# A change to a kernel

A Trainium2 kernel in raw Bass. Each change is traced through the code before it is run; then its result is given, and at the end why.

## The inputs

From the reference program:

~~~python
D_MODEL = 1024
BATCH = 1
SEQ = 128
DEPTH = 2
DEC_BATCH = 1
DEC_SEQ = 512
PAST_LEN = 128
GRID_W = 64
NORM_EPS = 1e-6
M_HEADS = 4
M_DH = 128
M_W = M_HEADS * M_DH
M_CHUNK = 64
G_HEADS = 4
G_DH = 128
G_W = G_HEADS * G_DH
G_CHUNK = 64
CONV_K = 5
A_HEADS = 8
A_KV = 2
A_DH = 64
A_GROUP = A_HEADS // A_KV
A_QW = A_HEADS * A_DH
A_KW = A_KV * A_DH
WINDOW = 128
A_BLOCK = 128
W_LEN = A_BLOCK + 2 * WINDOW
A_SCALE = A_DH ** -0.5
ROPE_BASE = 10000.0
P_HEADS = 8
P_NKEYS = 128
P_EXPERTS = P_NKEYS * P_NKEYS
P_DQ = 256
P_TOPK = 16
P_TOKBLOCK = 128
IN_SPLITS = (M_W, M_W, M_W, 2 * M_HEADS, 2 * M_HEADS, M_W,
             3 * G_W, 2 * G_HEADS, 2 * G_HEADS, G_W,
             A_QW, A_KW, A_KW, 3 * D_MODEL)
N_IN = sum(IN_SPLITS)
kernel_name = "hybrid_mlstm_gdn_swa_peer_diffusion_step"
F32 = jnp.float32
~~~

The reference program's inputs, by name, type and shape:

~~~text
x_prompt: float32 [1, 128, 1024]
x_sample: float32 [1, 512, 1024]
state_mlstm_C: float32 [1, 2, 2, 4, 128, 128]
state_mlstm_n: float32 [1, 2, 2, 4, 128]
state_mlstm_m: float32 [1, 2, 2, 4]
state_gdn_S: float32 [1, 2, 2, 4, 128, 128]
cache_attn_k: float32 [1, 2, 128, 2, 64]
cache_attn_v: float32 [1, 2, 128, 2, 64]
c: float32 [1, 1024]
c_ctx: float32 [1024]
ada_w: float32 [2, 1024, 6144]
ada_b: float32 [2, 6144]
norm1_g: float32 [2, 1024]
norm2_g: float32 [2, 1024]
w_in: float32 [2, 1024, 7968]
m_ig_b: float32 [2, 2, 4]
m_fg_b: float32 [2, 2, 4]
m_norm_g: float32 [2, 512]
g_conv_w: float32 [2, 5, 1536]
g_A_log: float32 [2, 2, 4]
g_dt_bias: float32 [2, 2, 4]
g_norm_g: float32 [2, 128]
a_qnorm_g: float32 [2, 64]
a_knorm_g: float32 [2, 64]
a_sink: float32 [2, 8]
w_br_m: float32 [2, 512, 1024]
w_br_g: float32 [2, 512, 1024]
w_br_a: float32 [2, 512, 1024]
w_out: float32 [2, 1024, 1024]
p_wq: float32 [2, 1024, 2048]
p_keys: float32 [2, 8, 2, 128, 128]
p_u: float32 [2, 16384, 1024]
p_v: float32 [2, 16384, 1024]
~~~

## The kernel

This version passes the check below. Parts that the changes do not touch are left out, as marked.

~~~python
import itertools
import math
import numpy as np
import concourse.bass as bass
from concourse import mybir
from contextlib import ExitStack, contextmanager
P = 128
DM = 1024
KD = DM // P
DEPTH = 2
NT = 5
TOK = NT * P
# ... lines 13 to 21 left out
PH, PK, PTOP = 8, 128, 16
# ... lines 23 to 69 left out
    before = np.where(col >= row, 0.0, -BIG)
    after = np.where(col <= row, 0.0, -BIG)
# ... lines 72 to 76 left out
def program(nc, A, outs, scratch):
# ... lines 78 to 84 left out
    mm = nc.tensor.matmul
    tr = nc.tensor.transpose
    ds = bass.ds
    V, S, G = nc.vector, nc.scalar, nc.gpsimd
# ... lines 89 to 93 left out
    with top:
        def sb(scope, name, shape, dt=f32):
            return scope.enter_context(nc.sbuf_tensor(name, shape, dt))
        def sem(name):
            s = stage_scope[-1].enter_context(nc.semaphore(name))
            stage_sems.append(s)
            return s
# ... lines 101 to 114 left out
        pb = [top.enter_context(nc.psum_tensor(f"pb{i}", [P, 512], f32)) for i in range(8)]
        x = sb(top, "x", [P, NT, DM])
        ident = sb(top, "identity", [P, P])[:, :]
# ... lines 118 to 125 left out
        def dram_cols(w, l, o, n):
            return w[l, :, o:o + n].rearrange("(k p) n -> p k n", p=P)
        chain_sem, chain_at = {}, {}
        def chain(name, eng):
            if name not in chain_sem:
                chain_sem[name], chain_at[name] = sem(f"{name}_chain"), 0
            def link(ins):
                chain_at[name] += 1
                ins.then_inc(chain_sem[name], 1)
                eng.wait_ge(chain_sem[name], chain_at[name])
            return link
        with stage():
            s_con = sem("constants_in")
            s_x = sem("x_in")
            s_cd = sem("cond_in")
            s_sil = sem("cond_done")
            s_lb = sem("base_cleared")
            with nc.Block() as block:
                @block.sync
                def _(sp):
                    sp.dma_start(ident[:, :], A["consts"][:, COFF["ident"][0]:COFF["ident"][0] + P]).then_inc(s_con, 16)
# ... lines 147 to 189 left out
        def stage_modulation(l):
            ada_in = [sem(f"ada_in{k}") for k in range(KD)]
            ada_b_in, ada_done, mod_done, mod_out, s_sq, s_ms, s_rt, s_rs = [sem("ada_" + n) for n in (
# ... lines 193 to 249 left out
        def norm_first(l, h, AB, proj_sems, chunks, Wb, Ws, ahead):
            s_in, s_mul, s_h, s_tr, s_evA, s_evV, con_in = [sem("nrm_" + n) for n in ("in", "mul", "h", "tr", "evA", "evV", "con_in")]
            w_in, w_hi, w_lo = proj_sems[0], proj_sems[1], proj_sems[2]
            with nc.Block() as block:
                @block.sync
                def _(sp):
# ... lines 256 to 259 left out
                    sp.dma_start(Wb[0][:, :, :], dram_cols(w, l, o, CW)).then_inc(w_in[0], 16)
# ... lines 261 to 263 left out
                    sp.dma_start(Wb[1][:, :, :], dram_cols(w, l, o, CW)).then_inc(w_in[1], 16)
# ... lines 265 to 271 left out
                def _(act):
                    act.wait_ge(w_in[0], 16)
                    S.activation(Ws[0][0][:, :, :], Wb[0][:, :, :], ACT.Copy).then_inc(w_hi, 1)
                    for t in range(NT):
                        for j in range(2):
                            act.wait_ge(s_tr, 2 * t + j + 1)
                            S.activation(hS[0][:, 4 * j:4 * j + 4, t * P:(t + 1) * P], v4(pb[2 * (t % 2) + j][:, :]), ACT.Copy).then_inc(s_evA, 1)
# ... lines 279 to 303 left out
        def gate_rows(l, scope, rowbuf):
            (r_w, r_wz, r_wc, r_clr, r_small, r_p1, r_p2, r_absz, r_exp, r_one, r_ln, r_ea, r_sg, r_mm, r_em, r_ai0, r_ai,
             r_wk0, r_wk, r_dsel, r_dec, r_tr, r_col, r_mout) = [sem("row_" + n) for n in (
# ... lines 307 to 319 left out
            def sync(sp):
                for j, o in enumerate((O_MI, O_GA)):
                    sp.dma_start(w16[:, j, :, :], dram_cols(A["w_in"], l, o, 16)).then_inc(r_w, 16)
# ... lines 323 to 357 left out
            def tensor_at(pe, i):
                if i == 0:
                    pe.wait_ge(r_wc, 16)
                    for j, (w, done) in enumerate(((w1, r_p1), (w2, r_p2))):
                        for k2, (o, n) in enumerate(HALVES):
                            product(pb[4 + 2 * j + k2][:, 0:n], lambda a, k: w[a][:, k, :], lambda a, k: hS[a][:, k, o:o + n], KD).then_inc(done, 1)
                elif i == 16:
                    pe.wait_ge(r_dsel, 1)
                    mm(pb[4][:, 0:80], ones, dsel[:, :, :].rearrange("p c r -> p (c r)"), start=True, stop=True).then_inc(r_dec, 1)
# ... lines 367 to 376 left out
            def scalar(act, i):
# ... lines 378 to 380 left out
                elif i == 4:
                    act.wait_ge(r_absz, 1)
                    S.activation(e_, e_, ACT.Exp, scale=-1.0).then_inc(r_exp, 1)
# ... lines 384 to 390 left out
                elif i == 11:
# ... lines 392 to 395 left out
                    S.activation(EM, m_, ACT.Exp, scale=-1.0).then_inc(r_em, 1)
# ... lines 397 to 457 left out
        def project_sems(name):
            return [sem(f"{name}_w_in{i}") for i in range(3)], *[sem(f"{name}_{n}") for n in ("w_hi", "w_lo", "product", "evac_act", "evac_dve")]
        def project(name, chunks, jobs, beside=None, nb=8, begun=None):
# ... lines 461 to 465 left out
            def run(l, Wb, Ws):
                n_raw = len(Wb)
                with nc.Block() as block:
                    @block.sync
                    def _(sp):
                        if "sync" in beside:
                            beside["sync"](sp)
                        for n, (w, o) in enumerate(chunks):
# ... lines 474 to 477 left out
                            sp.dma_start(Wb[n % n_raw][:, :, :], dram_cols(w, l, o, CW)).then_inc(in_[n % n_raw], 16)
# ... lines 479 to 506 left out
                    def _(act):
                        def weights_hi(n):
# ... lines 509 to 511 left out
                            S.activation(Ws[n % 2][0][:, :, :], Wb[n % n_raw][:, :, :], ACT.Copy).then_inc(hi, 1)
# ... lines 513 to 538 left out
        def stage_mlstm(l):
            ada_in = [sem(f"ada_in{b}") for b in range(4)]
            ada_b_in, ada_done, ada_sum, ada_gain, ada_out = [sem("ada_" + n) for n in ("bias_in", "product", "bias_added", "gained", "out")]
            (m_st_in, m_zero, m_kt, m_ktev, m_D, m_KQ, m_dm, m_E, m_S, m_inter, m_is, m_intra, m_num, m_kw, m_upd, m_C, m_out, m_O) = [
                sem("m_" + n) for n in ("state_in", "zeroed", "k_transposed", "k_tokens", "D", "KQ", "masked", "E", "S", "inter",
                                        "inter_scaled", "intra", "num", "k_weighted", "update", "C", "state_out", "O")]
            with ExitStack() as st:
# ... lines 546 to 568 left out
                with ExitStack() as sc:
# ... lines 570 to 587 left out
                    with nc.Block() as block:
# ... lines 589 to 698 left out
                        def _(act):
                            for t in range(NT):
                                act.wait_ge(m_kt, t + 1)
                                S.activation(kt[:, t, :, :], v4(pb[6 + t % 2][:, :]), ACT.Copy).then_inc(m_ktev, 1)
                            for p in range(NT):
# ... lines 704 to 706 left out
                                for d in range(2):
# ... lines 708 to 711 left out
                                    for h in range(4):
                                        last = S.activation(num[d][:, h, :], hp(bN[d][h // 2])[:, h % 2, :], ACT.Copy,
                                                            scale=cols[:, c, 0, 8 * d + h:8 * d + h + 1])
# ... lines 715 to 767 left out
        def finish_mixer(which, l, O, gate, gain, width):
            s_in, s_gg, s_sq, s_ms, s_rt, s_y, s_tr, s_ev = [sem(f"fin_{n}") for n in (
                "gain_in", "gate_gained", "squared", "mean_square", "root", "gated", "transposed", "evac")]
            with ExitStack() as st:
# ... lines 772 to 775 left out
                with nc.Block() as block:
# ... lines 777 to 780 left out
                    def _(act):
# ... lines 782 to 785 left out
                        for t in range(NT):
                            act.wait_ge(s_tr, t + 1)
                            S.activation(yT[which][:, :, t * P:(t + 1) * P], v4(pb[t % 2][:, :]), ACT.Copy).then_inc(s_ev, 1)
# ... lines 789 to 825 left out
        def stage_attention(l):
            (a_small, a_ctx, a_sq, a_ms, a_rt, a_nrm, a_rp, a_kv, a_dup, a_trq, a_evq, a_trk, a_evk, a_sc, a_msk, a_nm, a_df, a_ex, a_es, a_pt,
             a_pe, a_pv, a_o, a_ot, a_oe) = [sem("a_" + n) for n in (
# ... lines 829 to 831 left out
            with ExitStack() as st:
# ... lines 833 to 848 left out
                with nc.Block() as block:
# ... lines 850 to 864 left out
                    def _(act):
# ... lines 866 to 871 left out
                        for t in range(NT):
                            act.wait_ge(a_trq, t + 1)
                            S.activation(qT[:, :, t * P:(t + 1) * P], v4(pb[t % 2][:, :]), ACT.Copy).then_inc(a_evq, 1)
# ... lines 875 to 930 left out
                with ExitStack() as sc_:
# ... lines 932 to 940 left out
                    with nc.Block() as block:
                        @block.tensor
                        def _(pe):
                            def scores(t):
                                for h in range(AH):
                                    i = 8 * t + h
                                    if i >= 4:
                                        pe.wait_ge(a_msk, i - 3)
                                    r = slice(64 * (h % 2), 64 * (h % 2) + 64)
                                    q = qT[r, h // 2, t * P:(t + 1) * P]
                                    last = mm(pb[i % 4][:, 0:nloc[t]], q, kT[r, h // 4, lo[t] * P:(hi[t] + 1) * P], start=True, stop=True)
                                    if t:
                                        last = mm(pb[i % 4][:, nloc[t]:nk[t]], q, kT[r, h // 4, TOK:TOK + P], start=True, stop=True)
                                    last.then_inc(a_sc, 1)
# ... lines 955 to 1031 left out
                        def _(act):
                            for t in range(NT):
# ... lines 1034 to 1040 left out
                                for h in range(AH):
# ... lines 1042 to 1045 left out
                                    S.activation(pT[:, h % 2, 0:nk[t]], pb[4 + h % 2][:, 0:nk[t]], ACT.Copy).then_inc(a_pe, 1)
# ... lines 1047 to 1050 left out
        def stage_deltanet(l):
            (g_cw, g_cwt, g_cwe, g_pad, g_eps, g_cv, g_si, g_sq, g_ss, g_sr, g_ri, g_rb, g_nr, g_ktr, g_kte, g_vte,
             g_bai, g_sp) = [sem("g_" + n) for n in (
                "conv_w_in", "conv_w_transposed", "conv_w_evac", "pads_zeroed", "eps_set", "conv", "silu", "squared", "square_sum", "root",
                "inverse_norm", "inverse_norm_spread", "normed", "kv_transposed", "k_evac", "v_evac", "beta_decay", "spread_set")]
            (g_st_in, g_zero, g_D, g_KK, g_dm, g_E, g_QE, g_ket, g_A, g_at, g_atc, g_T, g_atm, g_X, g_Xc, g_Y, g_kb, g_W, g_Wc, g_vn, g_vnc,
             g_in, g_inc, g_it, g_O, g_up, g_S, g_out) = [sem("g_" + n) for n in (
# ... lines 1058 to 1060 left out
            with ExitStack() as st:
# ... lines 1062 to 1116 left out
                with ExitStack() as cst:
                    sq = sb(cst, "g_sq", [P, 2, TOK])
                    root = sb(cst, "g_root", [8, TOK])
                    coef = sb(cst, "g_coef", [8, 2])
                    pick = sb(cst, "g_pick", [P, 15])
                    spread = sb(cst, "g_spread", [8, 8, P])
                    with nc.Block() as block:
                        @block.gpsimd
                        def _(pool):
# ... lines 1126 to 1129 left out
                            G.memset(coef[0:4, 0:1], float(DH)).then_inc(g_eps, 1)
                            G.memset(coef[0:4, 1:2], DH * EPS).then_inc(g_eps, 1)
                            G.memset(pick[:, 7:8], 1.0).then_inc(g_eps, 1)
                        @block.scalar
                        def _(act):
# ... lines 1135 to 1141 left out
                            S.activation(root[:, P:TOK], pb[1][0:8, :], ACT.Sqrt, scale=coef[:, 0:1], bias=coef[:, 1:2]).then_inc(g_sr, 1)
                            for i in range(NT):
                                act.wait_ge(g_ktr, i + 1)
                                S.activation(vt[:, i, :], pb[6 + i % 2][:, :], ACT.Copy).then_inc(g_vte, 1)
                        @block.vector
                        def _(dve):
                            V.tensor_copy(spread[:, :, :], ident[0:8, 0:8, None].to_broadcast([8, 8, P])).then_inc(g_sp, 1)
# ... lines 1149 to 1158 left out
                        def _(pe):
                            pe.wait_ge(g_eps, 3)
                            for c in range(8):
                                pe.wait_ge(g_sq, c + 1)
                                mm(pb[0][0:8, 0:P], pick[:, 7 - c:15 - c], sq[:, c % 2, 0:P], start=(c == 0), stop=(c == 7))
                                mm(pb[1][0:8, :], pick[:, 7 - c:15 - c], sq[:, c % 2, P:TOK], start=(c == 0), stop=(c == 7)).then_inc(g_ss, 1)
                            for i in range(2 * NT):
                                t, o = i % NT, (8, 4)[i // NT]
                                if i == NT:
                                    pe.wait_ge(g_sp, 1)
                                    pe.wait_ge(g_ri, 1)
                                    for c in range(8):
# ... lines 1171 to 1173 left out
                                        mm(pb[3 + 2 * (c % 2)][:, :], spread[:, c, :], root[:, P:TOK],
# ... lines 1175 to 1178 left out
                                elif i >= 2:
                                    pe.wait_ge(g_vte, i - 1)
                                for h in range(4):
                                    last = tr(pb[6 + i % 2][:, h * P:(h + 1) * P], qkv[:, o + h, t * P:(t + 1) * P], ident)
# ... lines 1183 to 1188 left out
                with ExitStack() as sc:
                    buf = lambda n: [sb(sc, f"g_{n}{d}", [P, 512]) for d in both]
                    EX, AM, AtW, Tv, Tt, QE, kb, vb, kd, it = [buf(n) for n in ("EX", "AM", "AtW", "Tv", "Tt", "QE", "kb", "vb", "kd", "it")]
# ... lines 1192 to 1197 left out
                    with nc.Block() as block:
# ... lines 1199 to 1207 left out
                        def _(pool):
# ... lines 1209 to 1213 left out
                            for p in range(NT):
                                for d in both:
# ... lines 1216 to 1221 left out
                                    G.tensor_tensor(v4(vb[d][:, :]), v3, cols[:, c, 3, r:r + 4, None].to_broadcast([P, 4, DH]), ALU.mult)
# ... lines 1223 to 1233 left out
                        def _(pe):
                            pe.wait_ge(g_zero, 1)
                            for p in range(NT):
                                for d in both:
# ... lines 1238 to 1242 left out
                                    mm(B[0][:, :], betar[r, sl(c)], sel[r, :, :].rearrange("p h s -> p (h s)"), start=True, stop=False)
                                    for h in range(4):
                                        last = mm(B[0][:, sl(h)], sel[r, h, :], alpha[r, sl(c)], start=False, stop=(h == 3))
# ... lines 1246 to 1249 left out
                                    for h in range(4):
                                        mm(B[1][:, sl(h)], kT(h, c), kT(h, c), start=True, stop=True)
                                        last = mm(B[2][:, sl(h)], kT(h, c), qT(h, c), start=True, stop=True)
                                    last.then_inc(g_KK, 1)
                                for d in both:
# ... lines 1255 to 1258 left out
                                    for h in range(4):
                                        last = tr(B[3][:, sl(h)], Tv[d][:, sl(h)], ident)
                                    last.then_inc(g_ket, 1)
                                for d in both:
                                    u, B = 2 * p + d, bk[d]
                                    pe.wait_ge(g_A, u + 1)
                                    for h in range(4):
                                        last = tr(B[0][:, sl(h)], AM[d][:, sl(h)], ident)
                                    last.then_inc(g_at, 1)
                                for j in range(1, NLEV):
                                    for d in both:
# ... lines 1270 to 1273 left out
                                        for h in range(4):
                                            last = mm(B[1][:, sl(h)], AM[d][:, sl(h)], Tv[d][:, sl(h)], start=True, stop=True)
                                        last.then_inc(g_X, 1)
                                    for d in both:
# ... lines 1278 to 1280 left out
                                        for h in range(4):
                                            if j < NLEV - 1:
                                                mm(B[2][:, sl(h)], Tt[d][:, sl(h)], EX[d][:, sl(h)], start=True, stop=True)
                                            last = mm(B[3][:, sl(h)], EX[d][:, sl(h)], Tt[d][:, sl(h)], start=True, stop=True)
                                        last.then_inc(g_Y, 1)
                                for d in both:
# ... lines 1287 to 1289 left out
                                    for h in range(4):
                                        last = mm(B[1][:, sl(h)], kb[d][:, sl(h)], Tt[d][:, sl(h)], start=True, stop=True)
# ... lines 1292 to 1294 left out
                                for d in both:
                                    u, c, B = 2 * p + d, tile(d, p), bk[d]
                                    Sd = St[min(p, 1)][d]
                                    for h in range(4):
                                        last = mm(B[0][:, sl(h)], qT(h, c), Sd[:, sl(h)], start=True, stop=True)
                                    last.then_inc(g_in, 1)
                                    pe.wait_ge(g_Wc, u + 1)
                                    for h in range(4):
                                        mm(B[2][:, sl(h)], Tt[d][:, sl(h)], vb[d][:, sl(h)], start=True, stop=False)
                                        last = mm(B[2][:, sl(h)], AtW[d][:, sl(h)], Sd[:, sl(h)], start=False, stop=True)
                                    last.then_inc(g_vn, 1)
                                for d in both:
                                    u, B = 2 * p + d, bk[d]
                                    pe.wait_ge(g_vnc, u + 1)
                                    for h in range(4):
                                        last = mm(B[3][:, sl(h)], QE[d][:, sl(h)], Tv[d][:, sl(h)], start=True, stop=True)
                                    last.then_inc(g_it, 1)
                                    for h in range(4):
                                        last = mm(B[1][:, sl(h)], kd[d][:, sl(h)], Tv[d][:, sl(h)], start=True, stop=True)
                                    last.then_inc(g_up, 1)
                        @block.scalar
                        def _(act):
                            for p in range(NT):
# ... lines 1318 to 1320 left out
                                for d in both:
                                    act.wait_ge(g_at, 2 * p + d + 1)
                                    S.activation(AtW[d][:, :], bk[d][0][:, :], ACT.Copy).then_inc(g_atc, 1)
                                for j in range(1, NLEV):
                                    for d in both:
                                        act.wait_ge(g_X, 12 * p + 2 * (j - 1) + d + 1)
                                        S.activation(EX[d][:, :], bk[d][1][:, :], ACT.Copy).then_inc(g_Xc, 1)
                                for d in both:
                                    u, c, B = 2 * p + d, tile(d, p), bk[d]
                                    act.wait_ge(g_W, u + 1)
                                    S.activation(AtW[d][:, :], B[1][:, :], ACT.Copy, scale=-1.0).then_inc(g_Wc, 1)
                                for d in both:
# ... lines 1333 to 1336 left out
                                    for h in range(4):
                                        last = S.activation(it[d][:, sl(h)], B[0][:, sl(h)], ACT.Copy, scale=cols[:, c, 0, 8 * d + 4 + h:8 * d + 5 + h])
                                    last.then_inc(g_inc, 1)
                        @block.vector
                        def _(dve):
                            link = chain("dve", dve)
                            for p in range(NT):
# ... lines 1344 to 1359 left out
                                for d in both:
# ... lines 1361 to 1363 left out
                                    link(V.tensor_tensor(v4(Tv[d][:, :]), bc(ident), v4(Tv[d][:, :]), ALU.subtract))
                                    dve.wait_ge(g_atc, u + 1)
                                    link(V.tensor_tensor(v4(Tt[d][:, :]), v4(AtW[d][:, :]), lvlT(d, 0), ALU.mult))
                                    V.tensor_tensor(v4(Tt[d][:, :]), bc(ident), v4(Tt[d][:, :]), ALU.subtract).then_inc(g_T, 1)
# ... lines 1368 to 1400 left out
        def stage_merge(l):
            e_w, e_wb = [[sem(f"e_{n}{i}") for i in range(2)] for n in ("gate_w_in", "branch_w_in")]
            (e_hi, e_lo, e_gt, e_g, e_b, e_sg, e_pr, e_ad, e_tr, e_mhi, e_mlo, e_o, e_om, e_x) = [sem("e_" + n) for n in (
# ... lines 1404 to 1406 left out
            with ExitStack() as st:
                mg = sb(st, "mg", [P, NT, DM])
                Wg = [sb(st, f"e_Wg{i}", [P, KD, CW]) for i in range(2)]
                Ws = [[sb(st, f"e_W{part}{i}", [P, KD, CW], f32r) for part in ("hi", "lo")] for i in range(2)]
                Wr = [sb(st, f"e_Wr{i}", [P, 4, CW]) for i in range(2)]
                gt = sb(st, "e_gt", [P, 2, DM])
# ... lines 1413 to 1416 left out
                with nc.Block() as block:
                    @block.sync
                    def _(sp):
                        for n in range(NG3 + QB):
                            if n >= 2:
                                sp.wait_ge(e_lo, n - 1)
                            if n < NG3:
                                sp.dma_start(Wg[n % 2][:, :, :], dram_cols(A["w_in"], l, O_GATE + CW * n, CW)).then_inc(e_w[n % 2], 16)
# ... lines 1425 to 1427 left out
                            else:
                                sp.dma_start(Wg[n % 2][:, :, :], dram_cols(A["w_out"], l, CW * (n - NG3), CW)).then_inc(e_w[n % 2], 16)
                            if n == 1:
                                for g in range(2):
                                    sp.dma_start(gt[:, g, :], modd[g:g + 1, 2 * DM:3 * DM].to_broadcast([P, DM])).then_inc(e_gt, 16)
# ... lines 1433 to 1435 left out
                    def _(pe):
                        for n in range(NG3):
                            pe.wait_ge(e_lo, n + 1)
                            pe.wait_ge(e_wb[n % 2], 16 * (n // 2 + 1))
                            for t in range(NT):
# ... lines 1441 to 1444 left out
                                product(pb[2 * (i % 2)][:, 0:CW], lambda a, k: hS[a][:, k, ts], lambda a, k: Ws[n % 2][a][:, k, :], KD).then_inc(e_g, 1)
                                if i >= 2:
                                    pe.wait_ge(e_pr, i - 1)
                                for k in range(4):
                                    last = mm(pb[2 * (i % 2) + 1][:, 0:CW], yT[n // QB][:, k, ts], Wr[n % 2][:, k, :], start=(k == 0), stop=(k == 3))
                                last.then_inc(e_b, 1)
                        for t in range(NT):
# ... lines 1452 to 1454 left out
                            for j in range(2):
                                for k in range(4):
                                    last = tr(pb[4 + 2 * (t % 2) + j][:, k * P:(k + 1) * P], mg[:, t, (4 * j + k) * P:(4 * j + k + 1) * P], ident)
                                last.then_inc(e_tr, 1)
                        pe.wait_ge(e_pr, NG3 * NT)
                        for q in range(QB):
                            n = NG3 + q
                            pe.wait_ge(e_lo, n + 1)
                            for t in range(NT):
# ... lines 1464 to 1468 left out
                                product(pb[i % 2][:, 0:CW], lambda a, k: hS[a][:, k, t * P:(t + 1) * P], lambda a, k: Ws[n % 2][a][:, k, :], KD).then_inc(e_o, 1)
                    @block.scalar
                    def _(act):
                        def weights_hi(n):
# ... lines 1473 to 1475 left out
                            S.activation(Ws[n % 2][0][:, :, :], Wg[n % 2][:, :, :], ACT.Copy).then_inc(e_hi, 1)
# ... lines 1477 to 1485 left out
                        for t in range(NT):
                            for j in range(2):
                                act.wait_ge(e_tr, 2 * t + j + 1)
                                S.activation(hS[0][:, 4 * j:4 * j + 4, t * P:(t + 1) * P], v4(pb[4 + 2 * (t % 2) + j][:, :]), ACT.Copy).then_inc(e_mhi, 1)
# ... lines 1490 to 1492 left out
                    def _(dve):
# ... lines 1494 to 1510 left out
                        for q in range(QB):
                            if q < QB - 1:
                                weights_lo(NG3 + q + 1)
                            for t in range(NT):
# ... lines 1515 to 1518 left out
                                elif i == 0:
                                    dve.wait_ge(e_ad, NG3 * NT)
                                V.tensor_tensor(sg[:, i % 4, :], pb[i % 2][:, 0:CW], gt[:, min(t, 1), cw(q)], ALU.mult).then_inc(e_om, 1)
# ... lines 1522 to 1529 left out
                            else:
                                pool.wait_ge(e_ad, i - QB * NT + 1)
                                G.tensor_tensor(dst, dst, sg[:, i % 4, :], ALU.add).then_inc(e_ad, 1)
                        for i in range(QB * NT):
                            q, t = i // NT, i % NT
                            pool.wait_ge(e_om, i + 1)
                            G.tensor_tensor(x[:, t, cw(q)], x[:, t, cw(q)], sg[:, i % 4, :], ALU.add).then_inc(e_x, 1)
        RING = 6
        DRING = 10
        LIVE = 6
# ... lines 1540 to 1549 stand in the diff
                "keys_transposed", "keys_evac", "q", "q_evac", "scores", "scores_evac", "gt_in", "iota_in", "indices", "neg_max", "exp", "dot", "gelu", "coef", "diag", "v_product", "x_updated", "scores_read")]
            table_u = A["p_u"].rearrange("l e d -> (l e) d")
            table_v = A["p_v"].rearrange("l e d -> (l e) d")
            with ExitStack() as st:
                ub = sb(st, "ub", [P, RING, DM])
                qT = sb(st, "x_qT", [P, 2, P])
                sc = sb(st, "x_sc", [P, 3, 2, PK])
                gt = sb(st, "x_gt2", [P, DM])
                iota = sb(st, "x_iota", [P, PTOP])
                sv = sb(st, "x_sv", [P, 2, PTOP])
                si = sb(st, "x_si", [P, 2, PTOP], u32)
                sif = sb(st, "x_sif", [P, 2, PTOP])
                cand = sb(st, "x_cand", [P, PTOP, PTOP])
                fi = sb(st, "x_fi", [P, PTOP], u32)
                ab = sb(st, "x_ab", [P, 2, PTOP], u32)
                abf = sb(st, "x_abf", [P, 2, PTOP])
                eq = sb(st, "x_eq", [P, 2, PTOP, PTOP])
                e01 = sb(st, "x_e01", [P, 2, PTOP])
                ef = sb(st, "x_ef", [P, PTOP])
                fv = sb(st, "x_fv", [P, LIVE, PTOP])
                nm = sb(st, "x_nm", [P, LIVE, 3])
                idx = sb(st, "x_idx", [P, LIVE, PTOP], i32)
                dot = sb(st, "x_dots", [P, LIVE, PTOP])
                coef = sb(st, "x_coefs", [P, LIVE, PTOP])
                diag = sb(st, "x_diags", [P, DRING, P])
                ybuf = sb(st, "x_y", [P, 512])
                shift = sb(st, "x_shift", [P, DM])
                ss = sb(st, "nrm_ss", [P, 3, 8])
                norm_scale, norm_shift = (vb[:, 2, :], gt[:, :]), (vb[:, 3, :], shift[:, :])
# ... lines 1579 to 1588 stand in the diff
                        for n in range(1, 4):
                            sp.dma_start(Wq[:, :, 512 * n:512 * n + 512], dram_cols(A["p_wq"], l, 512 * n, 512)).then_inc(wq_in[n], 16)
                        sp.wait_ge(n_h, NT)
                        sp.dma_start(gt[:, :], modd[0:1, 5 * DM:6 * DM].to_broadcast([P, DM])).then_inc(x_gt, 16)
                        sp.wait_ge(x_add, 2)
# ... lines 1594 to 1605 stand in the diff
                            G.indirect_dma_start(ring[:, n % RING, :], None, table,
# ... lines 1607 to 1615 stand in the diff
                        def route(i):
                            b = i % LIVE
                            if i >= LIVE:
                                dve.wait_ge(x_vmm, PTOP * (i - LIVE + 1))
                            rows = [sc[:, i % 3, c, :] for c in range(2)]
                            dve.wait_ge(x_se, i + 1)
                            for r in range(2):
                                o = slice(8 * r, 8 * r + 8)
                                V.max(sv[:, 0, o], rows[0])
                                link(V.max(sv[:, 1, o], rows[1]))
# ... lines 1626 to 1633 left out
                            link(V.tensor_tensor(cand[:, :, :], sv[:, 0, :, None].to_broadcast([P, PTOP, PTOP]),
                                                 sv[:, 1, None, :].to_broadcast([P, PTOP, PTOP]), ALU.add))
# ... lines 1636 to 1650 left out
                            link(V.tensor_tensor(eq[:, :, :, :], abf[:, :, :, None].to_broadcast([P, 2, PTOP, PTOP]),
                                                 iota[:, None, None, :].to_broadcast([P, 2, PTOP, PTOP]), ALU.is_equal))
                            yield
                            link(V.tensor_tensor(eq[:, :, :, :], eq[:, :, :, :], sif[:, :, None, :].to_broadcast([P, 2, PTOP, PTOP]), ALU.mult))
# ... lines 1655 to 1657 left out
                            V.tensor_scalar(idx[:, b, :], ef[:, :], lbase[:, 0:1], None, ALU.add).then_inc(x_idx, 1)
                        def dot_row(i, s):
                            t, b, n = i // PH, i % LIVE, PTOP * i + s
                            dve.wait_ge(u_in[n % RING], 16 * (n // RING + 1))
                            V.tensor_tensor_reduce(out=ub[:, n % RING, :], in0=ub[:, n % RING, :], in1=h2[:, t, :], scale=1.0, scalar=0.0,
                                                   op0=ALU.mult, op1=ALU.add, accum_out=dot[:, b, s:s + 1]).then_inc(x_dot, 1)
                        def coefs(i):
                            b = i % LIVE
                            dve.wait_ge(x_ex, i + 1)
                            link(V.reciprocal(nm[:, b, 2:3], nm[:, b, 1:2]))
# ... lines 1668 to 1675 stand in the diff
                                link(V.tensor_tensor(ybuf[:, :], pb[2 * (t % 2) + j][:, :], gt[:, o], ALU.mult))
                                V.tensor_tensor(x[:, t, o], x[:, t, o], ybuf[:, :], ALU.add).then_inc(x_add, 1)
                                dve.wait_ge(x_add, 2 * t + j + 1)
                        def whole(pieces):
                            for _ in pieces:
                                pass
                        def rstd(first, last):
                            dve.wait_ge(n_sq, last)
                            V.tensor_scalar(ss[:, 2, first:last], ss[:, 0, first:last], 1.0 / DM, EPS, ALU.mult, ALU.add).then_inc(n_ms, 1)
                            dve.wait_ge(n_rt, 1 if first == 0 else 2)
                            V.reciprocal(ss[:, 0, first:last], ss[:, 1, first:last]).then_inc(n_rs, 1)
                            dve.wait_ge(n_rs, 1 if first == 0 else 2)
                        def norm(t):
                            g = min(t, 1)
                            dve.wait_ge(n_in1 if g else n_in0, 32)
                            V.scalar_tensor_tensor(out=h2[:, t, :], in0=x[:, t, :], scalar=ss[:, 0, t:t + 1], in1=norm_scale[g],
                                                   op0=ALU.mult, op1=ALU.mult).then_inc(n_mul, 1)
                            dve.wait_ge(n_mul, t + 1)
                            V.tensor_tensor(h2[:, t, :], h2[:, t, :], norm_shift[g], ALU.add).then_inc(n_h, 1)
                        rstd(0, 1)
                        norm(0)
                        for b in range(4):
                            dve.wait_ge(x_kt, b + 1)
                            V.tensor_copy(kT[:, 4 * b:4 * b + 4, :], v4(pb[b][:, :])).then_inc(x_ke, 1)
                        dve.wait_ge(x_iota, 16)
                        dve.wait_ge(n_h, 1)
                        whole(route(0))
                        rstd(1, NT)
                        for i in range(NG):
                            pieces = route(i + AHEAD) if i + AHEAD < NG else iter(())
                            if i == 0:
                                pieces = itertools.chain(route(1), pieces)
                            for s in range(PTOP):
                                dot_row(i, s)
                                if i == 0:
                                    next(pieces, None)
                                if s >= 2:
                                    next(pieces, None)
                                if s == 15 and 0 <= i < NT - 1:
                                    norm(i + 1)
                                    dve.wait_ge(n_h, i + 2)
                                if s == 2 and i >= 1:
                                    coefs(i - 1)
# ... lines 1719 to 1725 stand in the diff
                    @block.scalar
                    def _(act):
                        def weights(i):
                            b = i % LIVE
                            act.wait_ge(x_nm, i + 1)
                            S.activation(fv[:, b, :], fv[:, b, :], ACT.Exp, bias=nm[:, b, 0:1], accum_out=nm[:, b, 1:2]).then_inc(x_ex, 1)
                        def gelu(i):
                            act.wait_ge(x_dot, PTOP * (i + 1))
                            S.activation(dot[:, i % LIVE, :], dot[:, i % LIVE, :], ACT.Gelu).then_inc(x_gelu, 1)
                        def q_evac(i):
# ... lines 1736 to 1738 left out
                            S.activation(qT[:, :, :], pb[4 + i % 2][:, 0:2 * P].rearrange("p (c s) -> p c s", c=2), ACT.Copy).then_inc(x_qe, 1)
                        def sc_evac(i):
# ... lines 1741 to 1743 left out
                            S.activation(sc[:, i % 3, :, :], pb[6 + i % 2][:, 0:2 * P].rearrange("p (c s) -> p c s", c=2), ACT.Copy).then_inc(x_se, 1)
                        def norm_evac(t):
                            for j in range(2):
                                act.wait_ge(n_tr, 2 * t + j + 1)
                                S.activation(hT[:, 4 * j:4 * j + 4, t * P:(t + 1) * P], v4(pb[2 + j][:, :] if t else pb[4 + j][:, :]), ACT.Copy).then_inc(n_ev, 1)
                        for a, part in ((norm_scale, 4), (norm_shift, 3)):
                            act.dma_start(a[0], modd[0:1, part * DM:(part + 1) * DM].to_broadcast([P, DM])).then_inc(n_in0, 16)
                        for first, last in ((0, 1), (1, NT)):
                            for t in range(first, last):
                                S.activation(h2[:, t, :], x[:, t, :], ACT.Square, accum_out=ss[:, 0, t:t + 1]).then_inc(n_sq, 1)
                            act.wait_ge(n_ms, 1 if first == 0 else 2)
                            S.activation(ss[:, 1, first:last], ss[:, 2, first:last], ACT.Sqrt).then_inc(n_rt, 1)
# ... lines 1756 to 1758 left out
                                    q_evac(i)
                                    sc_evac(i)
                        for i in range(2, QAHEAD):
                            q_evac(i)
                            sc_evac(i)
                        for i in range(AHEAD):
                            weights(i)
                        gelu(0)
                        for i in range(NG):
# ... lines 1768 to 1776 stand in the diff
                                    norm_evac(i)
                            if i + 1 < NG:
                                gelu(i + 1)
                            if i + AHEAD < NG:
                                weights(i + AHEAD)
                            if i + QAHEAD < NG:
                                q_evac(i + QAHEAD)
                    @block.tensor
                    def _(pe):
                        def norm_transposes(t):
                            pe.wait_ge(n_h, t + 1)
                            for j in range(2):
                                bank = pb[2 + j] if t else pb[4 + j]
                                if t >= 2:
                                    pe.wait_ge(n_ev, 2 * t)
# ... lines 1792 to 1805 stand in the diff
                                if i < PH and h % 2 == 0:
                                    pe.wait_ge(wq_in[h // 2], 16)
                                if h == 0 and t:
                                    pe.wait_ge(n_ev, 2 * t + 2)
                                if i >= 2:
                                    pe.wait_ge(x_qe, i - 1)
                            share = 2 * KD // n_parts
                            for m in range(share * part, share * part + share):
                                c, k = m // KD, m % KD
                                last = mm(pb[4 + i % 2][:, c * P:(c + 1) * P], Wq[:, k, (2 * h + c) * P:(2 * h + c + 1) * P], hT[:, k, t * P:(t + 1) * P],
                                          start=(k == 0), stop=(k == KD - 1))
                            if part == n_parts - 1:
                                last.then_inc(x_q, 1)
                        def scores(i):
                            h = i % PH
                            pe.wait_ge(x_qe, i + 1)
                            if i >= 2:
                                pe.wait_ge(x_se, i - 1)
# ... lines 1824 to 1830 stand in the diff
                            t, h = i // PH, i % PH
                            if h == 0 and t == 1:
                                pe.wait_ge(n_ev, 2 * NT)
                            if h == 0 and t >= 2:
                                pe.wait_ge(x_add, 2 * (t - 1))
                            for s in range(PTOP):
                                n = PTOP * i + s
                                if s == 3 and i >= 1 and i - 1 + QAHEAD < NG:
                                    scores(i - 1 + QAHEAD)
                                if s == 6 and 0 <= i - 1 < NT - 1:
# ... lines 1841 to 1851 stand in the diff
            with ExitStack() as st:
                hT = sb(st, "h2T", [P, KD, TOK])
                h2 = sb(st, "h2", [P, NT, DM])
                Wq = sb(st, "Wq", [P, KD, 2 * PH * P])
                kT = sb(st, "kT", [P, 2 * PH, PK])
                vb = sb(st, "vb", [P, RING, DM])
                with stage():
                    stage_experts(l, h2, Wq, kT, vb)
        def stage_output():
            y_out = sem("y_out")
# ... lines 1862 to 1871 left out
_INS = ["x_prompt", "x_sample", "state_mlstm_C", "state_mlstm_n", "state_mlstm_m", "state_gdn_S", "cache_attn_k",
        "cache_attn_v", "c", "c_ctx", "ada_w", "ada_b", "norm1_g", "norm2_g", "w_in", "m_ig_b", "m_fg_b", "m_norm_g",
        "g_conv_w", "g_A_log", "g_dt_bias", "g_norm_g", "a_qnorm_g", "a_knorm_g", "a_sink", "w_br_m", "w_br_g", "w_br_a",
        "w_out", "p_wq", "p_keys", "p_u", "p_v"]
# ... lines 1876 to 1894 left out
~~~

## The check

Each version is built for the chip and then run in the instruction-level simulator with its race detector on. The run must end, and the outputs must be finite and agree with the reference within bounds. A version can fail by a data race, a semaphore race, a deadlock, NaN or inf, wrong values, a read of memory that it has not written, or a refusal by the build. The simulator fills memory that was never written with NaN and refuses most reads of bytes that still belong to an earlier tile. The race detector takes semaphore waits and drains, with what follows from them, as order. Queue order serves between TensorE's matmuls and transposes, except in the row-tile case below; on another engine it does not order a compute instruction's write after an earlier compute instruction's read, whatever the distance. It also counts as data races, when nothing orders them, two engines on one PSUM bank and 32-partition quadrant, reads included; two matmuls from different row tiles of one tiling mode into one bank and quadrant; and two Pool instructions in which different Q7 cores both read or both write the same 16 partitions, the cores being counted from each operand's start partition. A wait on an engine's compute instruction covers its earlier compute instructions. Most reads of SBUF or PSUM bytes last written under another tensor's name are refused, padding included.

## Change 1, to the kernel above

~~~diff
--- before.py
+++ after.py
@@ -1540,10 +1540,14 @@
         AHEAD, QAHEAD = 2, 5
         LAG = 24
         NG = NT * PH
+        SHARED = PTOP * (NG - 2)
+        on_dve = lambda n: n >= SHARED and n % 2 == 1
+        pe_rows = lambda n: n + 1 if n < SHARED else SHARED + (n - SHARED) // 2 + 1
+        dve_rows = lambda n: max(0, (n - SHARED + 1) // 2)
         def stage_experts(l, h2, Wq, kT, vb):
             wq_in = [sem(f"wq_in{n}") for n in range(4)]
-            keys_in, n_in0, n_in1, n_sq, n_ms, n_rt, n_rs, n_mul, n_h, n_tr, n_ev, x_base = [sem(n) for n in (
-                "keys_in", "nrm_in_prompt", "nrm_in_sample", "nrm_sq", "nrm_ms", "nrm_root", "nrm_rstd", "nrm_mul", "nrm_h", "nrm_tr", "nrm_ev", "next_base")]
+            keys_in, n_in0, n_in1, n_sq, n_ms, n_rt, n_rs, n_mul, n_h, n_tr, n_ev, x_base, x_acc = [sem(n) for n in (
+                "keys_in", "nrm_in_prompt", "nrm_in_sample", "nrm_sq", "nrm_ms", "nrm_root", "nrm_rstd", "nrm_mul", "nrm_h", "nrm_tr", "nrm_ev", "next_base", "v_on_dve")]
             u_in = [sem(f"u_in{i}") for i in range(RING)]
             v_in = [sem(f"v_in{i}") for i in range(RING)]
             (x_kt, x_ke, x_q, x_qe, x_s, x_se, x_gt, x_iota, x_idx, x_nm, x_ex, x_dot, x_gelu, x_coef, x_diag, x_vmm, x_add, x_rd) = [sem("x_" + n) for n in (
@@ -1579,10 +1583,10 @@
                 with nc.Block() as block:
                     @block.sync
                     def _(sp):
+                        sp.dma_start(Wq[:, :, 0:512], dram_cols(A["p_wq"], l, 0, 512)).then_inc(wq_in[0], 16)
                         for h in range(PH):
                             sp.dma_start(vb[:, h // 4, (h % 4) * 2 * P:(h % 4 + 1) * 2 * P].rearrange("p (c d) -> p c d", c=2),
                                          A["p_keys"][l, h, :, :, :].rearrange("c k d -> k c d")).then_inc(keys_in, 16)
-                        sp.dma_start(Wq[:, :, 0:512], dram_cols(A["p_wq"], l, 0, 512)).then_inc(wq_in[0], 16)
                         sp.dma_start(iota[:, :], A["consts"][:, COFF["iota16"][0]:COFF["iota16"][0] + 16]).then_inc(x_iota, 16)
                         for a, part in ((norm_scale, 4), (norm_shift, 3)):
                             sp.dma_start(a[1], modd[1:2, part * DM:(part + 1) * DM].to_broadcast([P, DM])).then_inc(n_in1, 16)
@@ -1594,12 +1598,16 @@
                         sp.dma_start(gt[:, :], modd[1:2, 5 * DM:6 * DM].to_broadcast([P, DM])).then_inc(x_gt, 16)
                     @block.gpsimd
                     def _(pool):
-                        def gather(n, table, ring, in_, used):
+                        def gather(n, table, ring, in_):
                             i, s = n // PTOP, n % PTOP
                             if s == 0:
                                 pool.wait_ge(x_idx, i + 1)
-                            if n >= RING:
-                                pool.wait_ge(used, n - RING + 1)
+                            if n >= RING and table is table_v and on_dve(n - RING):
+                                pool.wait_ge(x_acc, dve_rows(n - RING))
+                            elif n >= RING and table is table_v:
+                                pool.wait_ge(x_vmm, pe_rows(n - RING))
+                            elif n >= RING:
+                                pool.wait_ge(x_dot, n - RING + 1)
                             elif n == 0 and table is table_v:
                                 pool.wait_ge(x_kt, 4)
                                 pool.wait_ge(n_h, 1)
@@ -1607,9 +1615,9 @@
                                                  bass.IndirectOffsetOnAxis(ap=idx[:, i % LIVE, s:s + 1], axis=0)).then_inc(in_[n % RING], 16)
                         for n in range(PTOP * NG + LAG):
                             if n < PTOP * NG:
-                                gather(n, table_u, ub, u_in, x_dot)
+                                gather(n, table_u, ub, u_in)
                             if n >= LAG:
-                                gather(n - LAG, table_v, vb, v_in, x_vmm)
+                                gather(n - LAG, table_v, vb, v_in)
                     @block.vector
                     def _(dve):
                         link = chain("dve", dve)
@@ -1668,8 +1676,18 @@
                             dve.wait_ge(x_gelu, i + 1)
                             V.scalar_tensor_tensor(out=coef[:, b, :], in0=dot[:, b, :], scalar=nm[:, b, 2:3], in1=fv[:, b, :],
                                                    op0=ALU.mult, op1=ALU.mult).then_inc(x_coef, 1)
+                        def v_row(n):
+                            i, s, b = n // PTOP, n % PTOP, n // PTOP % LIVE
+                            dve.wait_ge(x_coef, i + 1)
+                            dve.wait_ge(v_in[n % RING], 16 * (n // RING + 1))
+                            if dve_rows(n) == 1:
+                                V.tensor_scalar(shift[:, :], vb[:, n % RING, :], coef[:, b, s:s + 1], None, ALU.mult).then_inc(x_acc, 1)
+                            else:
+                                dve.wait_ge(x_acc, dve_rows(n) - 1)
+                                V.scalar_tensor_tensor(out=shift[:, :], in0=vb[:, n % RING, :], scalar=coef[:, b, s:s + 1], in1=shift[:, :],
+                                                       op0=ALU.mult, op1=ALU.add).then_inc(x_acc, 1)
                         def close(t):
-                            dve.wait_ge(x_vmm, PTOP * PH * (t + 1))
+                            dve.wait_ge(x_vmm, pe_rows(PTOP * PH * (t + 1) - 1))
                             dve.wait_ge(x_gt, 16 * min(t + 1, 2))
                             for j in range(2):
                                 o = slice(512 * j, 512 * j + 512)
@@ -1719,7 +1737,16 @@
                                 if s == 8 and i >= PH + 2 and i % PH == 2:
                                     close(i // PH - 1)
                             whole(pieces)
+                        late = [n for n in range(SHARED, PTOP * NG) if on_dve(n)]
+                        for n in late[:3]:
+                            v_row(n)
                         coefs(NG - 1)
+                        for n in late[3:]:
+                            v_row(n)
+                        dve.wait_ge(x_acc, len(late))
+                        dve.wait_ge(x_gt, 32)
+                        link(V.tensor_tensor(shift[:, :], shift[:, :], gt[:, :], ALU.mult))
+                        link(V.tensor_tensor(x[:, NT - 1, :], x[:, NT - 1, :], shift[:, :], ALU.add))
                         V.tensor_scalar(lbase[:, :], lbase[:, :], float(NEXP), None, ALU.add).then_inc(x_base, 1)
                         close(NT - 1)
                         dve.wait_ge(x_base, 1)
@@ -1768,9 +1795,11 @@
                             act.wait_ge(x_coef, i + 1)
                             for s in range(PTOP):
                                 n = PTOP * i + s
-                                if n >= DRING:
-                                    act.wait_ge(x_vmm, n - DRING + 1)
-                                S.activation(diag[:, n % DRING, :], ident[:, :], ACT.Copy, scale=coef[:, i % LIVE, s:s + 1]).then_inc(x_diag, 1)
+                                if not on_dve(n):
+                                    m = pe_rows(n) - 1
+                                    if m >= DRING:
+                                        act.wait_ge(x_vmm, m - DRING + 1)
+                                    S.activation(diag[:, m % DRING, :], ident[:, :], ACT.Copy, scale=coef[:, i % LIVE, s:s + 1]).then_inc(x_diag, 1)
                                 if s == 5 and i >= 1 and i - 1 + QAHEAD < NG:
                                     sc_evac(i - 1 + QAHEAD)
                                 if s == 10 and 0 <= i - 1 < NT - 1:
@@ -1792,14 +1821,7 @@
                                 for k in range(4):
                                     last = tr(bank[:, k * P:(k + 1) * P], h2[:, t, (4 * j + k) * P:(4 * j + k + 1) * P], ident[:, :])
                                 last.then_inc(n_tr, 1)
-                        pe.wait_ge(keys_in, 16 * PH)
-                        for b in range(4):
-                            for j in range(4):
-                                last = tr(pb[b][:, j * P:(j + 1) * P], vb[:, (4 * b + j) // KD, ((4 * b + j) % KD) * P:((4 * b + j) % KD + 1) * P], ident[:, :])
-                            last.then_inc(x_kt, 1)
                         norm_transposes(0)
-                        pe.wait_ge(n_ev, 2)
-                        pe.wait_ge(x_ke, 4)
                         def q_product(i, part, n_parts):
                             t, h = i // PH, i % PH
                             if part == 0:
@@ -1824,7 +1846,16 @@
                             for c in range(2):
                                 last = mm(pb[6 + i % 2][:, c * P:(c + 1) * P], qT[:, c, :], kT[:, 2 * h + c, :], start=True, stop=True)
                             last.then_inc(x_s, 1)
-                        for i in range(QAHEAD):
+                        pe.wait_ge(n_ev, 2)
+                        q_product(0, 0, 1)
+                        pe.wait_ge(keys_in, 16 * PH)
+                        for b in range(4):
+                            for j in range(4):
+                                last = tr(pb[b][:, j * P:(j + 1) * P], vb[:, (4 * b + j) // KD, ((4 * b + j) % KD) * P:((4 * b + j) % KD + 1) * P], ident[:, :])
+                            last.then_inc(x_kt, 1)
+                        pe.wait_ge(x_ke, 4)
+                        scores(0)
+                        for i in range(1, QAHEAD):
                             q_product(i, 0, 1)
                             scores(i)
                         for i in range(NG):
@@ -1841,11 +1872,14 @@
                                     norm_transposes(i)
                                 if i + QAHEAD < NG:
                                     q_product(i + QAHEAD, s, PTOP)
-                                pe.wait_ge(x_diag, n + 1)
+                                if on_dve(n):
+                                    continue
+                                m = pe_rows(n) - 1
+                                pe.wait_ge(x_diag, m + 1)
                                 pe.wait_ge(v_in[n % RING], 16 * (n // RING + 1))
                                 for j in range(2):
-                                    last = mm(pb[2 * (t % 2) + j][:, :], diag[:, n % DRING, :], vb[:, n % RING, 512 * j:512 * j + 512],
-                                              start=(h == 0 and s == 0), stop=(h == PH - 1 and s == PTOP - 1))
+                                    last = mm(pb[2 * (t % 2) + j][:, :], diag[:, m % DRING, :], vb[:, n % RING, 512 * j:512 * j + 512],
+                                              start=(h == 0 and s == 0), stop=(n == PTOP * PH * (t + 1) - 1 or n == PTOP * NG - 2))
                                 last.then_inc(x_vmm, 1)
         def stage_peer(l):
             nonlocal hT
~~~

### Trace

1. Hunks in order.
 - Constants: SHARED and the lambdas `on_dve`, `pe_rows`, `dve_rows`; new semaphore `x_acc`.
 - sync: the `Wq[:, :, 0:512]` load moves ahead of the eight key loads.
 - gpsimd: the reuse wait of a `vb` slot becomes `x_acc` or `x_vmm`; that of `ub` stays `x_dot`.
 - vector: new `v_row` accumulates in `shift`; `close` waits on `pe_rows`; the tail runs 16 rows and adds `shift*gt` to `x[:, NT-1, :]`.
 - scalar: `diag` is indexed by m, odd late rows skipped.
 - tensor: `q_product(0)` moves ahead of the key transposes; the late loop skips odd rows; new `stop` condition.

2. Numbers. NG = 40, rows 0..639, SHARED = 16*38 = 608. `on_dve` takes 609, 611, ..., 639: 16 rows. `pe_rows(607)` = 608, (608) = 609, (609) = 609, (610) = 610, (638) = (639) = 608+15+1 = 624. `dve_rows(609)` = 1, (611) = 2, (639) = 16. TensorE increments `x_vmm` 608 + 16 = 624 times, so `close(4)` waiting on `pe_rows(639)` = 624 is reachable. For t = 0 it waits 128, as before.

3. Diag ring. For n = 608, m = 608; n = 610 gives 609; n = 638 gives 623. ACT waits `x_vmm >= m - DRING + 1`, which is exactly the row that used slot m%10 last. TensorE waits `x_diag >= m+1`, and both sides count m the same way. The `continue` stands after `scores`, `norm_transposes` and `q_product` in the printed loop, so only the two matmuls are skipped. On ACT the `s == 5` and `s == 10` branches lie outside the new `if`.

4. PSUM group of t = 4. It starts at n = 512 (h = 0, s = 0) in pb[0] and pb[1]. `stop` is set at n = 638; n = 639 is skipped. For t = 0..3 `stop` falls at 127, 255, 383 and 511, as before. Every group is closed before `close` reads it.

5. `vb` slot reuse. v gather 613 has n-RING = 607: waits `x_vmm >= 608`. Gather 614 waits `pe_rows(608)` = 609; 615 waits `x_acc >= 1`, incremented by `v_row(609)`; 639 waits `x_acc >= dve_rows(633)` = 13, which is row 633. RING is even, so a late slot keeps its reader. Can `v_in[n%6]` be met by a later gather's increments? The next gather into that slot is issued only after the reader has completed, and the reader waited for the full count 16*(n//6+1). No two fills of one slot are in flight together, so the sharing hazard the Trainium skill describes in its DMA page does not arise. Slots 0..5 at the start still depend on `x_kt >= 4` and `n_h >= 1` at n == 0; the new chain reaches that branch, since all earlier ones need n >= RING.

6. Is there a cycle around the DVE tail? DVE runs rows 609, 611 and 613 before `coefs(39)`. They need `x_coef >= 39`, given by `coefs(38)` at i = 39, s = 2. Gather 613 sits at pool trip n = 637, whose u gather needs `x_dot >= 632`; all 640 dots are already issued. It also needs `x_vmm >= 608`, meaning row 607 of i = 37, whose coefficients are out. Then `coefs(39)` needs `x_gelu >= 40`: `gelu(39)` follows ACT's diags of i = 38, the last being m = 615 with wait `x_vmm >= 606`. Nothing there depends on the tail. Rows 615..623 use coefficients of 38; 625..639 use 39, produced already. TensorE rows 624 onward need diags from `x_coef >= 40`, also produced. Gather 616 needs `x_vmm >= 610`, row 610, whose diag is from i = 38. The chain advances to 639 with no loop.

7. `route` waits at most `x_vmm >= 16*(39-6+1)` = 544, below 608, so counts there are unchanged. `coef` slots 2 and 3 (i = 38, 39) are not rewritten afterwards.

8. Who owns `shift`? It is `norm_shift[1]`, loaded by DMA and covered by `n_in1 >= 32` in `norm(1)`. Its last old reader is `norm(4)` at i = 3, whose add increments `n_h`, followed by `dve.wait_ge(n_h, 5)`. Thus the write-after-read on DVE, which queue order does not cover, is closed by that wait. Row 609 writes all 1024 columns with `tensor_scalar` before any accumulation, as `dve_rows(609) == 1` only there. Each later row waits `x_acc >= dve_rows(n) - 1`, so the read-after-write the Trainium skill warns about on VectorE has its semaphore.

9. Operands. `tensor_scalar` and `scalar_tensor_tensor` take a [P,1] fp32 pointer `coef[:, b, s:s+1]`, two SBUF tensors starting at partition 0, and output in place with the same pattern. The same quadrant holds throughout; no PSUM operand. Legal.

10. Final add. `dve.wait_ge(x_acc, 16)` covers all rows, `x_gt >= 32` the sample gate (loaded after `x_add >= 2`). `shift*gt` is linked, then the add into `x[:, 4, :]` is linked, so `close(4)` reads the updated x. Earlier readers of that slice are ACT's Square, closed by `n_sq` in `rstd(1, NT)`, and `norm(4)`, closed by `n_h`. The result is x + gt*(even part) + gt*(odd part), which equals the old sum apart from fp32 rounding order. No row is counted twice or lost.

11. TensorE prologue. `norm_transposes(0)` writes pb[4], pb[5] after `n_h >= 1`; DVE reaches `norm(0)` before it waits on `x_kt`, so no mutual wait. `n_ev >= 2` clears pb[4] and delivers hT for `q_product(0)`, which waits `wq_in[0]` itself. Key transposes go to pb[0..3] after `keys_in >= 128`, while ACT may read pb[4] in `q_evac(0)`: different banks. `scores(0)` follows `x_ke >= 4` and `x_qe >= 1`. ACT needs `x_q` 1, then `x_s` 1; both come without a return dependence on DVE's `route(0)`. Lines 1756-1758 are partly left out, but evacuations of q then scores in order 0, 1 match the printed calls. `q_product(1)` uses pb[5], already evacuated; `q_product(2)` waits `x_qe >= 1`.
 Removed waits `keys_in`, `n_ev` 2 and `x_ke` all reappear before their users: pb[2] for `norm_transposes(1)` and pb[0] for row 0 come after `x_ke >= 4`.

12. The sync reorder changes no destination: Wq columns 0..511 and `vb` slots 0, 1 are disjoint and each has its own semaphore. `x_acc` is made by `sem`, so it joins `stage_sems` like the rest and starts layer 1 as the others do.

13. Weighing. No count disagrees, no cycle forms, and no unordered pair was found. The riskiest new access is the overwriting of `shift` by row 609 after its use as the norm shift; `dve.wait_ge(n_h, i + 2)` at i = 3 closes it. Next is the reuse of `vb` slots read by DVE, closed by `pool.wait_ge(x_acc, dve_rows(n - RING))`. The forecast is that the version will pass; what remains is the risk in omitted lines.

Verdict before the run: it passes the check (chance of passing: 91 in 100).

### Result

The version passed the check. It also gave the right result on a Trainium2 chip.

## Why change 1 passed

A near version failed with a data race:

~~~text
PsumBankConflict: PSUM bank conflict (core 0): DVE READ(pb0) and the earlier PE WRITE(pb0) both use PSUM bank 0, partitions 0-31, and nothing orders them: the earlier instruction is PE instruction #8428 and engine DVE is only synchronized with PE instructions through #8427.
Prior Instruction I-25847 :  PE Matmult wait:S[v_in2]>=1712 out=[dt.float32@pb0_set:[[512, 128], [1, 512]]] in=[dt.float32@vb_set+2048:[[6144, 128], [1, 512]], dt.float32@x_diags_set+384:[[1280, 128], [1, 128]]] start_tensor_calc=False stop_tensor_calc=True tile_size=(128, 128) tile_position=(0, 0) 
[cut]
~~~

From that version to this one:

~~~diff
--- before.py
+++ after.py
@@ -1688,5 +1688,5 @@
                                                        op0=ALU.mult, op1=ALU.add).then_inc(x_acc, 1)
                         def close(t):
-                            dve.wait_ge(x_vmm, pe_rows(PTOP * PH * (t + 1) - 1) - (1 if t == NT - 1 else 0))
+                            dve.wait_ge(x_vmm, pe_rows(PTOP * PH * (t + 1) - 1))
                             dve.wait_ge(x_gt, 16 * min(t + 1, 2))
                             for j in range(2):
~~~

`close(NT - 1)` reads pb[0] and pb[1] on VectorE while TensorE may still be adding late rows. The new code skips 16 odd rows, so `x_vmm` ends at 608 + 16 = 624. The line `dve.wait_ge(x_vmm, pe_rows(PTOP * PH * (t + 1) - 1))` asks for `pe_rows(639)` = 608 + 31 // 2 + 1 = 624, the increment on row 638's last matmul.

The near version subtracted 1 for the last t and waited for 623, reached by row 636. Its message names the pair. The wait `S[v_in2]>=1712` is 16 * 107, so n // 6 = 106 in slot 2, n = 638. `x_diags_set+384` is slot 3, and 623 % 10 = 3. The write to pb0 is #8428, and DVE was synchronized only through #8427.

The deciding rule is the check's: two engines on one bank and quadrant need a semaphore order. The Trainium skill's PSUM page states the hazard for the chip too, as `PSUM_COLLISION`. The near version's chip behaviour is not run.

The other tight place is the tail. Pool issues u gather 639 before v gather 615, the first to wait on `x_acc`, so every dot can finish before `v_row(609)` is needed. `shift` is free by then through `dve.wait_ge(n_h, i + 2)` at i = 3.

The trace in hindsight. The forecast was right. Step 2 decided it: it recounted `x_vmm` to 624 and matched it with `pe_rows(639)`; step 4 tied `stop` at n = 638 to the close. The near version's message confirms that a wait one short of this count is a race. One detail is false: step 9 gives both instructions two tensors and an in-place output, but `V.tensor_scalar(shift[:, :], vb[:, n % RING, :], ...)` reads one tensor and writes another; only `scalar_tensor_tensor` fits that description. Its conclusion that both are legal stands. Step 6 reached a true end but took "all 640 dots are already issued" without showing that u gather 639 precedes v gather 615 on Pool; the printed loop shows it. Step 13 ranked the `shift` overwrite as riskiest, while the near version broke at the bank read. Step 11 rested partly on left-out ACT lines and step 12 on left-out stage lines; the pass settles both for the simulator, and the chip run gave the right result.

To carry over. When some iterations of a counted loop move to another engine, recount every wait on the old engine's semaphore, above all the final one before a PSUM read, against the increment of the last matmul that still runs there.
